# A change to a kernel

A Trainium2 kernel in Tile for eight cores. Each change is traced through the code before it is run; then its result is given, and at the end why.

## The inputs

From the reference program:

~~~python
D_MODEL = 1024
BATCH = 1
SEQ = 256
DEPTH = 4
GRID_W = 64
CTX_LEN = 256
N_MIXERS = 3
N_CONV_LAYERS = (DEPTH + 2) // 3
N_SSM_LAYERS = (DEPTH + 1) // 3
N_ATTN_LAYERS = DEPTH // 3
DEEPNORM_ALPHA = (2 * DEPTH) ** 0.25
DEEPNORM_BETA = (8 * DEPTH) ** -0.25
LN_EPS = 1e-5
RMS_EPS = 1e-6
CONV_WIDTH = 31
SSM_D_INNER = 2 * D_MODEL
SSM_HEAD_DIM = 64
SSM_HEADS = SSM_D_INNER // SSM_HEAD_DIM
SSM_GROUPS = 8
SSM_HPG = SSM_HEADS // SSM_GROUPS
SSM_STATE = 128
SSM_CONV_WIDTH = 5
SSM_CHUNK = 128
SSM_BC = SSM_GROUPS * SSM_STATE
SSM_XBC = SSM_D_INNER + 2 * SSM_BC
SSM_IN = SSM_D_INNER + SSM_XBC + 2 * SSM_HEADS
ATTN_HEAD_DIM = 64
ATTN_HEADS = D_MODEL // ATTN_HEAD_DIM
ATTN_KV_HEADS = 4
ATTN_Q_PER_KV = ATTN_HEADS // ATTN_KV_HEADS
ATTN_QKV = (ATTN_HEADS + 2 * ATTN_KV_HEADS) * ATTN_HEAD_DIM
ATTN_BLOCK = 128
ROPE_THETA = 10000.0
FFN_HIDDEN = -(-8 * D_MODEL // (3 * 256)) * 256
F32 = jnp.float32
kernel_name = "hybrid_conv_ssd_gqa_diffusion_trunk"
~~~

The reference program's inputs, by name, type and shape, before any split over the cores:

~~~text
x: bfloat16 [1, 256, 1024]
c: bfloat16 [1, 1024]
ctx: bfloat16 [1, 256, 1024]
c_ctx: bfloat16 [1024]
ada_w: bfloat16 [4, 1024, 6144]
ada_b: bfloat16 [4, 6144]
ln_mix_g: bfloat16 [4, 1024]
ln_mix_b: bfloat16 [4, 1024]
ln_ffn_g: bfloat16 [4, 1024]
ln_ffn_b: bfloat16 [4, 1024]
ffn_w1: bfloat16 [4, 1024, 2816]
ffn_w3: bfloat16 [4, 1024, 2816]
ffn_w2: bfloat16 [4, 2816, 1024]
conv_pw1_w: bfloat16 [2, 1024, 2048]
conv_pw1_b: bfloat16 [2, 2048]
conv_dw_w: bfloat16 [2, 31, 1024]
conv_dw_b: bfloat16 [2, 1024]
conv_norm_g: bfloat16 [2, 1024]
conv_norm_b: bfloat16 [2, 1024]
conv_pw2_w: bfloat16 [2, 1024, 1024]
conv_pw2_b: bfloat16 [2, 1024]
ssm_in_w: bfloat16 [1, 1024, 6208]
ssm_conv_w: bfloat16 [1, 5, 4096]
ssm_conv_b: bfloat16 [1, 4096]
ssm_a_log: bfloat16 [1, 64]
ssm_dt_bias: bfloat16 [1, 64]
ssm_d: bfloat16 [1, 32]
ssm_norm_g: bfloat16 [1, 2048]
ssm_out_w: bfloat16 [1, 2048, 1024]
attn_qkv_w: bfloat16 [1, 1024, 1536]
attn_q_norm: bfloat16 [1, 64]
attn_k_norm: bfloat16 [1, 64]
attn_out_w: bfloat16 [1, 1024, 1024]
~~~

## The kernel

This version passes the check below. Parts that the changes do not touch are left out, as marked.

~~~python
import numpy as np
import ml_dtypes
from concourse import mybir, bass
BF = mybir.dt.bfloat16
F32 = mybir.dt.float32
HF = mybir.dt.float16
ACT = mybir.ActivationFunctionType
OP = mybir.AluOpType
AX = mybir.AxisListType
G = [list(range(8))]
ALL = ("core_a", "core_b", "hbm")
ALPHA = 8.0 ** 0.25
LN_EPS = 1e-5
RMS_EPS = 1e-6
FT = (128, 128, 96)
def input_shard_spec():
    return {
        "x": (None, ALL, None),
        "ctx": (None, ALL, None),
        "ada_w": (None, None, ALL),
        "ada_b": (None, ALL),
        "ffn_w1": (None, None, ALL),
# ... lines 23 to 33 left out
def kernel(tc, ins, outs):
    nc = tc.nc
    V, S, P, T, D = nc.vector, nc.scalar, nc.gpsimd, nc.tensor, nc.sync
# ... lines 37 to 39 left out
    with tc.sbuf_pool(name="const", bufs=1) as cp, tc.sbuf_pool(name="wt", bufs=1) as wp, \
            tc.sbuf_pool(name="xch", bufs=1) as xp, tc.sbuf_pool(name="work", bufs=1) as kp, \
            tc.sbuf_pool(name="ada", bufs=3) as ap_, \
            tc.psum_pool(name="mm", bufs=5) as pm, tc.psum_pool(name="sm", bufs=3) as psm:
        def mm(dt=F32, n=512, p=128):
            return pm.tile([p, n], dt, name="mmps", tag="mm")
        def sm(dt=F32, n=512, p=128):
            return psm.tile([p, n], dt, name="smps", tag="sm")
        def cst(arr, name, dt=BF, eng=D):
            arr = np.ascontiguousarray(arr)
            a = arr.astype(ml_dtypes.bfloat16) if dt == BF else arr.astype(np.float32)
            h = nc.inline_tensor(a, name="c_" + name)
            t = cp.tile(list(a.shape), dt, name=name)
            eng.dma_start(out=t[:], in_=h[:])
            return t
        eye = np.eye(128)
        tri = np.triu(np.ones((128, 128)))
        blk = np.zeros((128, 128))
        blk[0:64, 0:64] = blk[64:, 64:] = 1.0 / 64
        dsel = np.zeros((128, 256))
        for hd in range(4):
            dsel[hd, (hd // 2) * 128 + 64 * (hd % 2):(hd // 2) * 128 + 64 * (hd % 2) + 64] = 1.0
        isel = np.zeros((128, 16))
        for r in range(8):
            for q in (0, 32, 64):
                isel[q + r, r] = 1.0
                isel[q + r, 8 + r] = -1.0
        ident = cst(eye, "ident", eng=S)
        idh = cp.tile([128, 128], HF, name="idh")
        V.tensor_copy(idh[:], ident[:])
        def rows_T(name, parts, n, eng=D, zero=False):
            st = kp.tile([128, 128], BF, name=name + "_r", tag="rowsT", bufs=4)
            if zero:
                V.memset(st[:], 0.0)
            for r0, cnt, src, *cs in parts:
                dst = st[r0:r0 + cnt, cs[0]:cs[1]] if cs else st[r0:r0 + cnt, :]
                if len(cs) > 2:
                    dst = dst.rearrange("o (d f) -> o d f", d=2)
                eng.dma_start(out=dst, in_=src)
            ps = sm(BF)
            T.transpose(ps[:, 0:n], st[0:n, :], ident[0:n, 0:n])
            t = cp.tile([128, n], F32, name=name)
            V.tensor_copy(t[:], ps[:, 0:n])
            return t
        cT = rows_T("cT", [
            (0, 8, ins["c_ctx"][:].rearrange("(k p) -> k p", p=128)),
            (8, 8, ins["c"][0, :].rearrange("(k p) -> k p", p=128)),
            (16, 24, ins["ada_b"][:, :].rearrange("l (j p) -> (l j) p", p=128)),
        ], 40)
        chain = []
        def big(out, in_):
            ins_ = D.dma_start(out=out, in_=in_).ins
            if len(chain) >= 2:
                tc.add_manual_dep(ins_, chain[-2].name, mybir.DependencyInfo(mybir.DependencyClass.Sync, mybir.DependencyReason.DATA),
                                  reason="short queue")
            chain.append(ins_)
        adaw = {}
        def load_ada(i):
            src = ins["ada_w"][i].rearrange("(k p) c -> p k c", p=128)
            for hf in range(2):
                t = ap_.tile([128, 8, 384], BF, name="adaw", tag="adaw")
                big(out=t[:], in_=src[:, :, hf * 384:(hf + 1) * 384])
                adaw[i, hf] = t
        pw1, pw2, w1, w3, w2 = {}, {}, {}, {}, {}
        def load_conv(j):
            t = wp.tile([128, 8, 256], BF, name=f"pw1_{j}", tag="pw1")
            src = ins["conv_pw1_w"][j].rearrange("(k p) c -> p k c", p=128)
            big(out=t[:, :, 0:128], in_=src[:, :, ds(pid * 128, 128)])
            big(out=t[:, :, 128:256], in_=src[:, :, ds(pid * 128 + 1024, 128)])
            pw1[j] = t
            t = wp.tile([128, 8, 128], BF, name=f"pw2_{j}", tag="pw2")
            big(out=t[:], in_=ins["conv_pw2_w"][j].rearrange("(k p) c -> p k c", p=128))
            pw2[j] = t
        def load_ffn(i):
            for d, nm in ((w1, "ffn_w1"), (w3, "ffn_w3")):
                t = wp.tile([128, 8, 352], BF, name=f"{nm}_{i}", tag=nm, bufs=2)
                big(out=t[:], in_=ins[nm][i].rearrange("(k p) c -> p k c", p=128))
                d[i] = t
            t = wp.tile([128, 3, 1024], BF, name=f"w2_{i}", tag="w2", bufs=2)
            src = ins["ffn_w2"][i]
            big(out=t[:, 0:2, :], in_=src[0:256, :].rearrange("(k p) c -> p k c", p=128))
            big(out=t[0:96, 2, :], in_=src[256:352, :])
            w2[i] = t
        hcur = {}
        X0 = {}
        for s, nm in ((0, "ctx"), (1, "x")):
            xr = kp.tile([32, 1024], BF, name="xr", tag=f"zs{s}")
            S.dma_start(out=xr[:], in_=ins[nm][0, :, :])
            ps = sm(BF)
            for k in range(8):
                T.transpose(ps[:, k * 32:(k + 1) * 32], xr[:, k * 128:(k + 1) * 128], ident[0:32, 0:32])
            xb = kp.tile([128, 256], BF, name=f"xb{s}", tag=f"y2{s}")
            V.tensor_copy(xb[:], ps[:, 0:256])
            h = kp.tile([128, 8, 32], F32, name=f"h{s}", tag=f"h{s}", bufs=2)
            V.tensor_copy(h[:].rearrange("p a b -> p (a b)"), ps[:, 0:256])
            hcur[s] = h
            t = xp.tile([128, 8, 256], BF, name=f"X{s}", tag=f"aa_R{s}")
            with tc.collective(replica_groups=G, shared_outs=[t[:]], sems=1, stream=s) as cc:
                inc = cc.remote_dma_broadcast_einops(t[:], xb[:], remote_sem=cc.sems[0], repeat="R p f -> S p R f")
                cc.wait_inc(cc.sems[0], inc, acquire=[t[:]])
            X0[s] = t
        load_ada(0)
        cA = cst(np.concatenate([np.full((128, 128), 1.0 / 1024), np.where(tri > 0, 0.0, -1e30), np.where(tri.T > 0, 0.0, -1e30),
                                 np.full((128, 128), 1.0 / 256), blk, dsel, isel], axis=1), "cA", eng=S)
        ones_ln, nmf, nmb = cA[:, 0:128], cA[:, 128:256], cA[:, 256:384]
        ones256, ones64, dsel, isel = cA[:, 384:512], cA[:, 512:640], cA[:, 640:896], cA[0:72, 896:912]
        load_conv(0)
        dww = rows_T("dww", [
            (0, 62, ins["conv_dw_w"][:, :, :].rearrange("l t c -> (l t) c")),
            (62, 2, ins["conv_dw_b"][:, :]),
            (64, 2, ins["conv_pw2_b"][:, :]),
            (66, 2, ins["conv_pw1_b"][:, ds(pid * 128, 128)]),
            (68, 2, ins["conv_pw1_b"][:, ds(pid * 128 + 1024, 128)]),
        ], 70, eng=S)
        lnv = rows_T("lnv", [
            (0, 32, ins["ln_mix_g"][:, :].rearrange("l (k p) -> (l k) p", p=128)),
            (32, 32, ins["ln_mix_b"][:, :].rearrange("l (k p) -> (l k) p", p=128)),
            (64, 32, ins["ln_ffn_g"][:, :].rearrange("l (k p) -> (l k) p", p=128)),
            (96, 32, ins["ln_ffn_b"][:, :].rearrange("l (k p) -> (l k) p", p=128)),
        ], 128, eng=S)
        eye8 = nc.inline_tensor(np.eye(8, dtype=np.float32), name="c_eye8")
        sel8 = cp.tile([128, 8], F32, name="sel8")
        S.dma_start(out=sel8[:], in_=eye8[ds(pid, 1), :].broadcast_to([128, 8]))
        scw = ins["ssm_conv_w"][0]
        scb = ins["ssm_conv_b"][0]
        sv_parts = [
            (0, 16, ins["conv_norm_g"][:, :].rearrange("l (k p) -> (l k) p", p=128)),
            (16, 16, ins["conv_norm_b"][:, :].rearrange("l (k p) -> (l k) p", p=128)),
        ]
        sv_parts += [
            (32, 5, scw[:, ds(pid * 256, 128)]), (37, 5, scw[:, ds(pid * 256 + 128, 128)]),
            (42, 5, scw[:, ds(pid * 128 + 2048, 128)]), (47, 5, scw[:, ds(pid * 128 + 3072, 128)]),
            (52, 2, scb[ds(pid * 256, 256)].rearrange("(k p) -> k p", p=128)),
# ... lines 173 to 176 left out
        ]
        for r0, nm in ((58, "ssm_a_log"), (59, "ssm_dt_bias")):
            sv_parts.append((r0, 1, ins[nm][0:1, :].rearrange("o (d f) -> o d f", d=2)[:, :, ds(pid * 4, 4)], 0, 8, 2))
        for r0, nm in ((61, "attn_q_norm"), (62, "attn_k_norm")):
            sv_parts.append((r0, 1, ins[nm][0:1, :].unsqueeze(1).broadcast_to([1, 2, 64]), 0, 128, 2))
        sv = rows_T("sv", sv_parts, 63, eng=P, zero=True)
        alog, dtbf, qkg = sv[0:8, 58:59], sv[0:8, 59:60], sv[:, 61:63]
        dcb = cp.tile([4, 1], BF, name="dcb")
        V.tensor_copy(dcb[:], sv[0:4, 60:61])
        ps = sm()
        for t_ in range(2):
            T.matmul(ps[:, t_:t_ + 1], lhsT=dsel[0:4, t_ * 128:t_ * 128 + 128], rhs=dcb[:], start=True, stop=True)
        dcol = cp.tile([128, 2], F32, name="dcol")
        V.tensor_copy(dcol[:], ps[:, 0:2])
        aneg = cp.tile([8, 1], F32, name="aneg")
        S.activation(aneg[:], alog, ACT.Exp)
        V.tensor_scalar(aneg[:], aneg[:], -1.0, None, OP.mult)
        load_ada(1)
        load_ffn(0)
        wz = wp.tile([128, 8, 768], BF, name="wz", tag="wz")
        wdt = wp.tile([128, 8, 8], BF, name="wdt")
        wo_s = wp.tile([128, 2, 1024], BF, name="wo_s")
# ... lines 199 to 202 left out
        big(out=wz[:, :, 640:768], in_=src[:, :, ds(pid * 128 + 5120, 128)])
        big(out=wdt[:, :, 0:4], in_=src[:, :, ds(pid * 4 + 6144, 4)])
        big(out=wdt[:, :, 4:8], in_=src[:, :, ds(pid * 4 + 6176, 4)])
        sgn = cst(np.stack([np.repeat([1.0, -1.0], 4), np.repeat([0.0, 1.0], 4)], axis=1), "sgn", F32, eng=S)
        I8 = cst(np.eye(8), "I8", F32, eng=S)
        big(out=wo_s[:], in_=ins["ssm_out_w"][0].rearrange("(k p) c -> p k c", p=128))
        load_ada(2)
        load_ffn(1)
        wq = wp.tile([128, 8, 320], BF, name="wq")
        src = ins["attn_qkv_w"][0].rearrange("(k p) c -> p k c", p=128)
        kvh = pid // 2
# ... lines 214 to 216 left out
        big(out=wq[:, :, 256:320], in_=src[:, :, ds(kvh * 64 + 1280, 64)])
        pr = np.zeros((128, 128))
        for i in range(64):
            pr[2 * i + 1, 2 * i] = -1.0
            pr[2 * i, 2 * i + 1] = 1.0
        tok = np.arange(256)
        inv = (10000.0 ** (-np.arange(0, 32, 2, dtype=np.float32) / 32)).astype(np.float32)
        ang = np.concatenate([(tok // 64)[:, None] * inv, (tok % 64)[:, None] * inv], axis=1).astype(np.float32)
        ang = np.repeat(ang, 2, axis=1).T
        cF = cst(np.concatenate([pr, np.tile(np.cos(ang), (2, 1)), np.tile(np.sin(ang), (2, 1))], axis=1), "cF", F32)
        prot, cosT, sinT = cF[:, 0:128], cF[:, 128:384], cF[:, 384:640]
        wo_a = wp.tile([128, 8, 128], BF, name="wo_a")
        big(out=wo_a[:], in_=ins["attn_out_w"][0].rearrange("(k p) c -> p k c", p=128))
        load_ada(3)
        load_ffn(2)
        load_conv(1)
        load_ffn(3)
        eps_rms = cp.tile([128, 1], F32, name="eps_rms")
        V.memset(eps_rms[:], RMS_EPS)
        eps_ln = cp.tile([128, 1], F32, name="eps_ln")
        V.memset(eps_ln[:], LN_EPS)
        one_c = cp.tile([128, 1], F32, name="one_c")
        V.memset(one_c[:], 1.0)
        def bc(dst, src_, pat, mode, stream):
            with tc.collective(replica_groups=G, shared_outs=[dst[:]], sems=1, stream=stream) as cc:
                (recv,) = cc.sems
                inc = cc.remote_dma_broadcast_einops(dst[:], src_[:], remote_sem=recv, **{mode: pat})
                cc.wait_inc(recv, inc, acquire=[dst[:]])
        def allgather(src_, shape, dt, tag, stream):
            dst = xp.tile([shape[0], 8] + shape[1:], dt, name="ag_" + tag, tag="ag_" + tag)
            d2 = dst if len(shape) == 2 else None
            bc(dst, src_, "R p f -> S p R f", "repeat", stream)
            return dst
        def a2a(src_, f, tag, stream):
            dst = xp.tile([128, 8, f], HF, name="aa_" + tag, tag="aa_" + tag)
            bc(dst, src_, "R p S f -> S p R f", "rearrange", stream)
            return dst
        lng = {("m", i): (lnv[:, 8 * i:8 * i + 8], lnv[:, 32 + 8 * i:40 + 8 * i]) for i in range(4)}
        lng.update({("f", i): (lnv[:, 64 + 8 * i:72 + 8 * i], lnv[:, 96 + 8 * i:104 + 8 * i]) for i in range(4)})
        silc = cp.tile([128, 8, 2], HF, name="silc")
        for s in range(2):
            S.activation(silc[:, :, s], cT[:, 8 * s:8 * s + 8], ACT.Silu)
        M, GB, nonlocal_sc = {}, {}, {}
        def ada(i):
            ps = sm()
            for j in range(6):
                for k in range(8):
                    T.matmul(ps[:, 2 * j:2 * j + 2], lhsT=adaw[i, j // 3][:, k, (j % 3) * 128:(j % 3 + 1) * 128],
                             rhs=silc[:, k, :], start=(k == 0), stop=(k == 7))
            mine = cp.tile([128, 12], F32, name=f"adm{i}")
            V.tensor_tensor(mine[:].rearrange("p (j s) -> p j s", s=2), ps[:, 0:12].rearrange("p (j s) -> p j s", s=2),
                            cT[:, 16 + 6 * i:22 + 6 * i].unsqueeze(2).broadcast_to([128, 6, 2]), OP.add)
            m = cp.tile([128, 8, 12], F32, name=f"mod{i}")
            bc(m, mine, "R p f -> S p R f", "repeat", "ada")
            M[i] = m[:].rearrange("p r (j s) -> p (r j) s", s=2)
            prep(i)
        def mq(i, q, s):
            return M[i][:, q * 8:(q + 1) * 8, s]
        def prep(i):
            nonlocal_sc[i] = sc = cp.tile([128, 96], F32, name=f"sc{i}")
            V.tensor_scalar(sc[:], M[i].rearrange("p a s -> p (a s)"), 1.0, None, OP.add)
            for q, key in ((0, ("f", i - 1)), (3, ("m", i))):
                if key[1] < 0:
                    continue
                g, b = lng[key]
                t = cp.tile([128, 2, 16], F32, name=f"gb{q}{i}")
                scq = sc[:, q * 16 + 16:q * 16 + 32].rearrange("p (c s) -> p c s", s=2)
                tg, tb_ = (t[:, z, :].rearrange("p (c s) -> p c s", s=2) for z in range(2))
                V.tensor_tensor(tg, scq, g.unsqueeze(2).broadcast_to([128, 8, 2]), OP.mult)
                V.tensor_tensor(tb_, scq, b.unsqueeze(2).broadcast_to([128, 8, 2]), OP.mult)
                V.tensor_tensor(tb_, tb_, M[i][:, q * 8:q * 8 + 8, :], OP.add)
                GB[key] = (tg, tb_)
        def gown(key, i, s):
            t = cp.tile([128, 8], F32, name="go_" + key)
            o = cp.tile([128, 1], F32, name="gr_" + key)
            V.tensor_tensor(t[:], mq(i, 2, s), sel8[:], OP.mult)
            V.tensor_reduce(o[:], t[:], AX.X, OP.add)
            return o
        def bt(ap):
            return ap.unsqueeze(2).broadcast_to([128, 8, 32])
        def bk(ap):
            return ap.unsqueeze(1).broadcast_to([128, 8, 32])
        scr = cp.tile([128, 1], F32, name="scr")
        def table(f):
            S.activation(scr[:], one_c[:], f)
        def stats(r16, r, s):
            sq = kp.tile([128, 8, 32], BF, name="st", tag=f"st{s}")
            S.activation(sq[:], r16[:], ACT.Square)
            ps = sm()
            for k in range(8):
                T.matmul(ps[:, 0:32], lhsT=ones_ln, rhs=r16[:, k, :], start=(k == 0), stop=(k == 7))
            for k in range(8):
                T.matmul(ps[:, 32:64], lhsT=ones_ln, rhs=sq[:, k, :], start=(k == 0), stop=(k == 7))
            var = kp.tile([128, 32], F32, name="var", tag=f"var{s}")
            m2 = kp.tile([128, 32], F32, name="m2", tag=f"m2{s}")
            d = kp.tile([128, 8, 32], F32, name="d", tag=f"d{s}")
            S.activation(m2[:], ps[:, 0:32], ACT.Square)
            V.tensor_tensor(d[:], r[:], bk(ps[:, 0:32]), OP.subtract)
            V.tensor_tensor(var[:], ps[:, 32:64], m2[:], OP.subtract)
            V.tensor_scalar(var[:], var[:], 0.0, None, OP.max)
            S.activation(var[:], var[:], ACT.Ln, bias=eps_ln[:])
            S.activation(var[:], var[:], ACT.Exp, scale=-0.5)
            return d, var
        def post(s, y, lg, GBt, last=False):
            hf = hcur[s][:].rearrange("p a b -> p (a b)")
            r16 = kp.tile([128, 8, 32], HF, name="r16", tag=f"r16{s}")
            r = kp.tile([128, 8, 32], F32, name="r", tag=f"r{s}")
            V.scalar_tensor_tensor(r16[:].rearrange("p a b -> p (a b)"), hf, ALPHA, y, OP.mult, OP.add)
            V.scalar_tensor_tensor(r[:].rearrange("p a b -> p (a b)"), hf, ALPHA, y, OP.mult, OP.add)
            d, rstd = stats(r16, r, s)
            table(ACT.Silu)
            g, b = lng[lg]
            if last:
                h = kp.tile([128, 8, 32], BF, name="hb", tag="hb")
                V.tensor_tensor(r[:], d[:], bt(g), OP.mult)
                V.tensor_tensor(r[:], r[:], bk(rstd[:]), OP.mult)
                V.tensor_tensor(h[:], r[:], bt(b), OP.add)
                return h
            u = kp.tile([128, 8, 32], HF, name="u", tag=f"u{s}", bufs=2)
            V.tensor_tensor(r[:], d[:], bt(GBt[0]), OP.mult)
            V.tensor_tensor(r[:], r[:], bk(rstd[:]), OP.mult)
            V.tensor_tensor(u[:], r[:], bt(GBt[1]), OP.add)
            U = ag_u(u, s)
            h = kp.tile([128, 8, 32], F32, name=f"h{s}", tag=f"h{s}", bufs=2)
            V.tensor_tensor(d[:], d[:], bk(rstd[:]), OP.mult)
            V.tensor_tensor(d[:], d[:], bt(g), OP.mult)
            V.tensor_tensor(h[:], d[:], bt(b), OP.add)
            hcur[s] = h
            return U
        def ag_u(u, s):
            dst = xp.tile([128, 8, 256], HF, name=f"U{s}", tag=f"U{s}")
            bc(dst, u[:].rearrange("p a b -> p (a b)"), "R p f -> S p R f", "repeat", s)
            return dst
        def rhs_k(U, k):
            return U[:, :, k * 32:(k + 1) * 32]
        def v3(ap):
            return ap.rearrange("p (a b) -> p a b", b=32)
        def reduce_rs(R):
            ps = mm()
            for c in range(8):
                T.matmul(ps[:, 0:256], lhsT=idh[:], rhs=R[:, c, :], start=(c == 0), stop=(c == 7))
            return ps[:, 0:256]
        def rowpar(s, ktiles, gate):
            Y = xp.tile([128, 8, 8, 32], HF, name=f"Y{s}", tag=f"Y{s}")
            for c in range(8):
                ps = mm()
                n = len(ktiles)
                for q, (lf, rh) in enumerate(ktiles):
                    T.matmul(ps[:, 0:256], lhsT=lf(c), rhs=rh, start=(q == 0), stop=(q == n - 1))
                if c % 2:
                    S.activation(Y[:, :, c, :], v3(ps[:, 0:256]), ACT.Copy, scale=gate[:, c:c + 1])
                else:
                    V.tensor_scalar(Y[:, :, c, :], v3(ps[:, 0:256]), gate[:, c:c + 1], None, OP.mult)
            return a2a(Y[:].rearrange("p s c t -> p s (c t)"), 256, f"R{s}", s)
        def gate_tile(key, i, q, s):
            return mq(i, q, s)
        def ffn(s, i, U):
            hid = kp.tile([128, 3, 256], HF, name="hid", tag=f"hid{s}")
            for m in range(3):
                n = FT[m]
                p1, p3 = mm(), mm()
                for w, p in ((w1[i], p1), (w3[i], p3)):
                    for k in range(8):
# ... lines 380 to 383 left out
                sl = kp.tile([128, 256], HF, name="sl", tag=f"sl{s}", bufs=2)
                S.activation(sl[0:n, :], p1[0:n, 0:256], ACT.Silu)
                V.tensor_tensor(hid[0:n, m, :], sl[0:n, :], p3[0:n, 0:256], OP.mult)
            kt = [(lambda c, m=m: w2[i][0:FT[m], m, c * 128:(c + 1) * 128], hid[0:FT[m], m, :]) for m in range(3)]
            R = rowpar(s, kt, gate_tile(f"f{i}{s}", i, 5, s))
            yield
            table(ACT.Ln)
            return reduce_rs(R)
        diag = {}
        def build_diag(j):
            t = wp.tile([128, 31, 128], BF, name="diag", tag="diag")
            for tp in range(31):
                V.tensor_scalar(t[:, tp, :], ident[:], dww[:, j * 31 + tp:j * 31 + tp + 1], 0.5, OP.mult, OP.mult)
            diag[j] = t
        def conv(s, i, U):
            j = i // 3
            pg, pa = mm(), mm()
            for o, p in ((128, pg), (0, pa)):
                for k in range(8):
                    T.matmul(v3(p[:, 0:256]), lhsT=pw1[j][:, k, o:o + 128], rhs=rhs_k(U, k), start=(k == 0), stop=(k == 7))
            hb = kp.tile([128, 1], F32, name="hbias", tag=f"hbias{s}")
            V.tensor_scalar(hb[:], dww[:, 68 + j:69 + j], 0.5, None, OP.mult)
            th = kp.tile([128, 256], F32, name="th", tag=f"th{s}")
            S.activation(th[:], pg[:, 0:256], ACT.Tanh, bias=hb[:], scale=0.5)
            av = kp.tile([128, 256], F32, name="av", tag=f"av{s}")
            V.tensor_scalar(av[:], pa[:, 0:256], dww[:, 66 + j:67 + j], None, OP.add)
            vp = kp.tile([128, 286], HF, name="vp", tag=f"vp{s}")
            V.memset(vp[:, 0:15], 0.0)
            V.memset(vp[:, 271:286], 0.0)
            V.scalar_tensor_tensor(vp[:, 15:271], th[:], 1.0, av[:], OP.add, OP.mult)
            yield
            pc = mm()
            for tp in range(31):
                T.matmul(pc[:, 0:256], lhsT=diag[j][:, tp, :], rhs=vp[:, tp:tp + 256], start=(tp == 0), stop=(tp == 30))
            y1 = kp.tile([128, 8, 32], HF, name="y1", tag=f"y1{s}")
            V.tensor_scalar(y1[:].rearrange("p a b -> p (a b)"), pc[:, 0:256], dww[:, 62 + j:63 + j], None, OP.add)
            R1 = a2a(y1[:], 32, f"R1{s}", s)
            yield
            table(ACT.Ln)
            d, rstd = stats(R1, R1, s)
            table(ACT.Silu)
            V.tensor_tensor(d[:], d[:], bt(sv[:, 8 * j:8 * j + 8]), OP.mult)
            V.tensor_tensor(d[:], d[:], bk(rstd[:]), OP.mult)
            V.tensor_tensor(d[:], d[:], bt(sv[:, 16 + 8 * j:24 + 8 * j]), OP.add)
            wn = kp.tile([128, 8, 32], HF, name="wn", tag=f"wn{s}")
            S.activation(wn[:], d[:], ACT.Silu)
            W = ag_u(wn, s)
            yield
            po = mm()
            for k in range(8):
                T.matmul(v3(po[:, 0:256]), lhsT=pw2[j][:, k, :], rhs=rhs_k(W, k), start=(k == 0), stop=(k == 7))
            go = gown(f"{i}{s}", i, s)
            y2 = kp.tile([128, 8, 32], HF, name="y2", tag=f"y2{s}")
            V.tensor_scalar(y2[:].rearrange("p a b -> p (a b)"), po[:, 0:256], dww[:, 64 + j:65 + j], go[:], OP.add, OP.mult)
            R2 = a2a(y2[:], 32, f"R2{s}", s)
            yield
            table(ACT.Ln)
            return R2[:].rearrange("p a b -> p (a b)")
        sdiag = wp.tile([128, 20, 128], BF, name="sdiag")
        cum3s = []
        for s in range(2):
            t = cp.tile([72, 256], BF, name=f"cum3{s}")
# ... lines 446 to 448 left out
        def ssm(s, U):
            zs = kp.tile([128, 2, 256], HF, name="zs", tag=f"zs{s}")
            xp_ = kp.tile([128, 4, 260], HF, name="xpad", tag=f"xpad{s}")
            V.memset(xp_[:, :, 0:2], 0.0)
            V.memset(xp_[:, :, 258:260], 0.0)
            pd = mm()
            for k in range(8):
                T.matmul(v3(pd[0:8, 0:256]), lhsT=wdt[:, k, :], rhs=rhs_k(U, k), start=(k == 0), stop=(k == 7))
# ... lines 457 to 467 left out
            xbc = kp.tile([128, 4, 256], HF, name="xbc", tag=f"xbc{s}")
# ... lines 469 to 474 left out
            dt = kp.tile([8, 256], F32, name="dt", tag=f"th{s}")
            e = kp.tile([8, 256], F32, name="dte", tag=f"av{s}")
# ... lines 477 to 481 left out
            dta = kp.tile([8, 256], F32, name="dta", tag=f"d{s}")
            V.tensor_scalar(dta[:], dt[:], aneg[:], None, OP.mult)
            cum = kp.tile([8, 256], F32, name="cum", tag=f"r{s}")
            V.tensor_tensor_scan(cum[:], dta[:], dta[:], 0.0, OP.add, OP.bypass)
            ce = kp.tile([8, 2], F32, name="ce", tag=f"ce{s}")
# ... lines 487 to 495 left out
            tk = kp.tile([128, 2, 2, 8], F32, name="tk", tag=f"tk{s}")
# ... lines 497 to 508 left out
            xt = kp.tile([128, 2, 256], HF, name="xt", tag=f"xt{s}")
# ... lines 510 to 514 left out
            xd = kp.tile([128, 2, 2, 256], HF, name="xd", tag=f"xd{s}")
# ... lines 516 to 519 left out
            cb = kp.tile([128, 2, 384], BF, name="cb", tag=f"cb{s}")
# ... lines 521 to 527 left out
            if s == 0:
                btk = kp.tile([128, 2, 128], HF, name="btk", tag="btk")
# ... lines 530 to 533 left out
                for dr in range(2):
                    xw = kp.tile([128, 2, 256], HF, name="xw", tag="cs", bufs=2)
# ... lines 536 to 541 left out
                    hT = cp.tile([128, 256], HF, name=f"hT{dr}")
# ... lines 543 to 545 left out
            g2 = kp.tile([128, 2, 256], F32, name="g2", tag=f"g2{s}")
            sq = kp.tile([128, 2, 256], BF, name="sq", tag=f"sq{s}")
            def expand(hd):
# ... lines 549 to 551 left out
                for dr in range(2):
# ... lines 553 to 565 left out
                    L = kp.tile([128, 384], HF, name="L", tag="L", bufs=2)
                    S.activation(L[:], pe[:, 0:384], ACT.Exp)
                    mt = kp.tile([128, 384], BF, name="mt", tag="mt", bufs=4)
# ... lines 569 to 571 left out
                if s == 1:
                    ec = kp.tile([128, 2, 256], HF, name="ec", tag="ec", bufs=2)
                    S.activation(ec[:].rearrange("p a b -> p (a b)"), pc[:], ACT.Exp)
                    cs = kp.tile([128, 2, 256], HF, name="cs", tag="cs", bufs=2)
# ... lines 576 to 580 left out
            for hd in range(5):
                mats = expand(hd) if hd < 4 else None
                if pend is not None:
# ... lines 584 to 587 left out
                    for q, (lh, rh, i0, n) in enumerate(pend):
                        T.matmul(py[rows, i0:i0 + n], lhsT=lh, rhs=rh, start=(q == 0), stop=(q == len(pend) - 1),
                                 skip_group_check=True)
                    if h0 % 2 == 1:
                        t_ = h0 // 2
                        V.scalar_tensor_tensor(g2[:, t_, :], xbc[:, t_, :], dcol[:, t_:t_ + 1], py[:, 0:256], OP.mult, OP.add)
                        V.tensor_tensor(g2[:, t_, :], g2[:, t_, :], zs[:, t_, :], OP.mult)
                        S.activation(sq[:, t_, :], g2[:, t_, :], ACT.Square)
                pend = mats
                if hd in (1, 2):
                    yield
            yield
            pr_ = mm()
            for t_ in range(2):
                T.matmul(pr_[:, 0:256], lhsT=ones256[:], rhs=sq[:, t_, :], start=(t_ == 0), stop=(t_ == 1))
            rs = kp.tile([128, 256], F32, name="rs", tag="rs")
            S.activation(rs[:], pr_[:, 0:256], ACT.Ln, bias=eps_rms[:])
            S.activation(rs[:], rs[:], ACT.Exp, scale=-0.5)
            gn = kp.tile([128, 2, 256], HF, name="gn", tag=f"xt{s}")
            for t_ in range(2):
                V.scalar_tensor_tensor(gn[:, t_, :], g2[:, t_, :], sv[:, 56 + t_:57 + t_], rs[:], OP.mult, OP.mult)
            kt = [(lambda c, m=m: wo_s[:, m, c * 128:(c + 1) * 128], gn[:, m, :]) for m in range(2)]
            R = rowpar(s, kt, gate_tile(f"s{s}", 1, 2, s))
            yield
            table(ACT.Ln)
            return reduce_rs(R)
        kT = cp.tile([128, 512], HF, name="kT")
        vt = cp.tile([128, 4, 64], HF, name="vt")
        ones_h = cp.tile([128, 64], BF, name="ones_h")
        V.memset(ones_h[:], 1.0)
        def rms_rope(ps, gcol, rope, dst):
            sq_ = kp.tile([128, 256], BF, name="asq", tag="asq")
            S.activation(sq_[:], ps[:, 0:256], ACT.Square)
            p = mm()
            T.matmul(p[:, 0:256], lhsT=ones64[:], rhs=sq_[:], start=True, stop=True)
            rs = kp.tile([128, 256], F32, name="ars", tag="rs")
            S.activation(rs[:], p[:, 0:256], ACT.Ln, bias=eps_rms[:])
            S.activation(rs[:], rs[:], ACT.Exp, scale=-0.5)
            if not rope:
                V.scalar_tensor_tensor(dst, ps[:, 0:256], qkg[:, gcol:gcol + 1], rs[:], OP.mult, OP.mult)
                return
            kn = kp.tile([128, 256], F32, name="kn", tag="th0")
            V.scalar_tensor_tensor(kn[:], ps[:, 0:256], qkg[:, gcol:gcol + 1], rs[:], OP.mult, OP.mult)
            p2 = mm()
            T.matmul(p2[:, 0:256], lhsT=prot[:], rhs=kn[:], start=True, stop=True)
            t1 = kp.tile([128, 256], F32, name="rt1", tag="th1")
            V.tensor_tensor(t1[:], kn[:], cosT[:], OP.mult)
            t2 = kp.tile([128, 256], F32, name="rt2", tag="av0")
            V.tensor_tensor(t2[:], p2[:, 0:256], sinT[:], OP.mult)
            V.tensor_tensor(dst, t1[:], t2[:], OP.add)
        def attn_kv(s, U):
            pk = mm()
# ... lines 640 to 645 left out
            vT = kp.tile([64, 256], HF, name="vT", tag="vT")
# ... lines 647 to 651 left out
        def attn_q(U):
# ... lines 653 to 655 left out
            qT = kp.tile([128, 256], HF, name="qT", tag="qT")
# ... lines 657 to 666 left out
            for hd in range(2):
                pT = kp.tile([128, 4, 256], HF, name="pT", tag="pT", bufs=2)
                pTs.append(pT)
                for qt in range(2):
                    p = pss[2 * hd + qt]
                    mx = kp.tile([128, 1], F32, name="mx", tag="mx", bufs=2)
                    V.tensor_reduce(mx[:], p[:], AX.X, OP.max)
                    V.tensor_scalar(mx[:], mx[:], -0.125, None, OP.mult)
                    pb = kp.tile([128, 512], HF, name="pb", tag="ec", bufs=2)
# ... lines 676 to 687 left out
            rd = kp.tile([128, 256], F32, name="rd", tag="rs")
            V.reciprocal(rd[:], pd_[:, 0:256])
            o = kp.tile([128, 256], HF, name="o", tag="o")
            V.tensor_tensor(o[:], po[:, 0:256], rd[:], OP.mult)
            O = xp.tile([128, 8, 256], HF, name="U1", tag="U1")
            bc(O, o[:], "R p f -> S p R f", "repeat", 1)
            yield
            pf = mm()
            for k in range(8):
                T.matmul(pf[:, 0:256], lhsT=wo_a[:, k, :], rhs=O[:, k, :], start=(k == 0), stop=(k == 7))
            go = gown("2a", 2, 1)
            y2 = kp.tile([128, 8, 32], HF, name="y2", tag="y21")
            V.tensor_scalar(y2[:].rearrange("p a b -> p (a b)"), pf[:, 0:256], go[:], None, OP.mult)
            R2 = a2a(y2[:], 32, "R21", 1)
            yield
            table(ACT.Ln)
            return R2[:].rearrange("p a b -> p (a b)")
        def mix_post(s, i, y):
            return post(s, y, ("m", i), [t[:, :, s] for t in GB["m", i]])
        def ffn_post(s, i, y):
            if i == 3:
                return post(s, y, ("f", 3), None, last=True)
            return post(s, y, ("f", i), [t[:, :, s] for t in GB["f", i]])
        def first_u(s):
            U = xp.tile([128, 8, 256], HF, name=f"U{s}", tag=f"U{s}")
            for k in range(8):
                o_, i_ = U[:, :, k * 32:(k + 1) * 32], X0[s][:, :, k * 32:(k + 1) * 32]
                sc, sh = nonlocal_sc[0][:, 16 + 2 * k + s:17 + 2 * k + s], M[0][:, k, s:s + 1]
                if k % 2:
                    S.activation(o_, i_, ACT.Identity, scale=sc, bias=sh)
                else:
                    V.tensor_scalar(o_, i_, sc, sh, OP.mult, OP.add)
            return U
        def trunk(s):
            U = first_u(s)
            y = yield from conv(s, 0, U)
            U = mix_post(s, 0, y)
            yield
            y = yield from ffn(s, 0, U)
            U = ffn_post(s, 0, y)
            yield
            y = yield from ssm(s, U)
            U = mix_post(s, 1, y)
            yield
            y = yield from ffn(s, 1, U)
            U = ffn_post(s, 1, y)
            yield
            attn_kv(s, U)
            if s == 0:
                return
            y = yield from attn_q(U)
            U = mix_post(1, 2, y)
            yield
            y = yield from ffn(1, 2, U)
            U = ffn_post(1, 2, y)
            yield
            y = yield from conv(1, 3, U)
            U = mix_post(1, 3, y)
            yield
            y = yield from ffn(1, 3, U)
            return ffn_post(1, 3, y)
        sd = lambda m, tp: V.tensor_scalar(sdiag[:, m * 5 + tp, :], ident[:], sv[:, 32 + m * 5 + tp:33 + m * 5 + tp], None, OP.mult)
        extra = {
            4: [lambda: ada(1)],
            6: [lambda m=m, tp=tp: sd(m, tp) for m in range(4) for tp in range(5)],
            16: [lambda: ada(2)],
            24: [lambda: ada(3)],
            25: [lambda: build_diag(1)],
        }
        with tc.manual_schedule(engines={mybir.EngineType.PE, mybir.EngineType.SP}):
            ada(0)
            build_diag(0)
            live = {0: trunk(0), 1: trunk(1)}
            n, hb = 0, None
            while live:
                for s in (0, 1):
                    if s not in live:
                        continue
                    try:
                        next(live[s])
                    except StopIteration as e_:
                        del live[s]
                        hb = e_.value
                n += 1
                for f in extra.get(n, ()):
                    f()
        fin = kp.tile([128, 256], BF, name="fin", tag="wn1")
        ps = sm(BF)
        for k in range(8):
            T.transpose(ps[32 * (k // 2):32 * (k // 2) + 32, (k % 2) * 128:(k % 2) * 128 + 128], hb[:, k, :], ident[:])
        V.tensor_copy(fin[:], ps[:, 0:256])
        og = xp.tile([128, 8, 256], BF, name="og", tag="U1")
# ... lines 780 to 784 left out
~~~

## The check

Each version is built for the chip and then run in the instruction-level simulator with its race detector on. The run must end, and the outputs must be finite and agree with the reference within bounds. A version can fail by a data race, a semaphore race, a deadlock, NaN or inf, wrong values, a read of memory that it has not written, or a refusal by the build. The simulator fills memory that was never written with NaN and refuses most reads of bytes that still belong to an earlier tile. Tile gives a tile its slot at its first write; tiles of one tag take their slots in the order in which the code first writes them, while other ready work may be reordered; a deadlock over slots is found when the kernel is built.

## Change 1, to the kernel above

~~~diff
--- before.py
+++ after.py
@@ -40,7 +40,8 @@
     with tc.sbuf_pool(name="const", bufs=1) as cp, tc.sbuf_pool(name="wt", bufs=1) as wp, \
             tc.sbuf_pool(name="xch", bufs=1) as xp, tc.sbuf_pool(name="work", bufs=1) as kp, \
             tc.sbuf_pool(name="ada", bufs=3) as ap_, \
-            tc.psum_pool(name="mm", bufs=5) as pm, tc.psum_pool(name="sm", bufs=3) as psm:
+            tc.psum_pool(name="mm", bufs=5) as pm, tc.psum_pool(name="sm", bufs=3) as psm, \
+            tc.manual_schedule(engines={mybir.EngineType.PE, mybir.EngineType.SP, mybir.EngineType.Activation}):
         def mm(dt=F32, n=512, p=128):
             return pm.tile([p, n], dt, name="mmps", tag="mm")
         def sm(dt=F32, n=512, p=128):
@@ -76,11 +77,18 @@
                 if len(cs) > 2:
                     dst = dst.rearrange("o (d f) -> o d f", d=2)
                 eng.dma_start(out=dst, in_=src)
-            ps = sm(BF)
-            T.transpose(ps[:, 0:n], st[0:n, :], ident[0:n, 0:n])
             t = cp.tile([128, n], F32, name=name)
-            V.tensor_copy(t[:], ps[:, 0:n])
+            def fin():
+                ps = sm(BF)
+                T.transpose(ps[:, 0:n], st[0:n, :], ident[0:n, 0:n])
+                V.tensor_copy(t[:], ps[:, 0:n])
+            finish[name] = fin
             return t
+        finish = {}
+        xrs = {}
+        for s, nm in ((0, "ctx"), (1, "x")):
+            xrs[s] = kp.tile([32, 1024], BF, name="xr", tag=f"zs{s}")
+            S.dma_start(out=xrs[s][:], in_=ins[nm][0, :, :])
         cT = rows_T("cT", [
             (0, 8, ins["c_ctx"][:].rearrange("(k p) -> k p", p=128)),
             (8, 8, ins["c"][0, :].rearrange("(k p) -> k p", p=128)),
@@ -120,11 +128,16 @@
             big(out=t[:, 0:2, :], in_=src[0:256, :].rearrange("(k p) c -> p k c", p=128))
             big(out=t[0:96, 2, :], in_=src[256:352, :])
             w2[i] = t
+        load_ada(0)
+        load_conv(0)
         hcur = {}
         X0 = {}
-        for s, nm in ((0, "ctx"), (1, "x")):
-            xr = kp.tile([32, 1024], BF, name="xr", tag=f"zs{s}")
-            S.dma_start(out=xr[:], in_=ins[nm][0, :, :])
+        finish["cT"]()
+        silc = cp.tile([128, 8, 2], HF, name="silc")
+        for s in range(2):
+            S.activation(silc[:, :, s], cT[:, 8 * s:8 * s + 8], ACT.Silu)
+        for s in range(2):
+            xr = xrs[s]
             ps = sm(BF)
             for k in range(8):
                 T.transpose(ps[:, k * 32:(k + 1) * 32], xr[:, k * 128:(k + 1) * 128], ident[0:32, 0:32])
@@ -138,19 +151,19 @@
                 inc = cc.remote_dma_broadcast_einops(t[:], xb[:], remote_sem=cc.sems[0], repeat="R p f -> S p R f")
                 cc.wait_inc(cc.sems[0], inc, acquire=[t[:]])
             X0[s] = t
-        load_ada(0)
-        cA = cst(np.concatenate([np.full((128, 128), 1.0 / 1024), np.where(tri > 0, 0.0, -1e30), np.where(tri.T > 0, 0.0, -1e30),
-                                 np.full((128, 128), 1.0 / 256), blk, dsel, isel], axis=1), "cA", eng=S)
-        ones_ln, nmf, nmb = cA[:, 0:128], cA[:, 128:256], cA[:, 256:384]
-        ones256, ones64, dsel, isel = cA[:, 384:512], cA[:, 512:640], cA[:, 640:896], cA[0:72, 896:912]
-        load_conv(0)
         dww = rows_T("dww", [
             (0, 62, ins["conv_dw_w"][:, :, :].rearrange("l t c -> (l t) c")),
             (62, 2, ins["conv_dw_b"][:, :]),
             (64, 2, ins["conv_pw2_b"][:, :]),
             (66, 2, ins["conv_pw1_b"][:, ds(pid * 128, 128)]),
             (68, 2, ins["conv_pw1_b"][:, ds(pid * 128 + 1024, 128)]),
-        ], 70, eng=S)
+            (70, 16, ins["conv_norm_g"][:, :].rearrange("l (k p) -> (l k) p", p=128)),
+            (86, 16, ins["conv_norm_b"][:, :].rearrange("l (k p) -> (l k) p", p=128)),
+        ], 102, eng=S)
+        cA = cst(np.concatenate([np.full((128, 128), 1.0 / 1024), np.where(tri > 0, 0.0, -1e30), np.where(tri.T > 0, 0.0, -1e30),
+                                 np.full((128, 128), 1.0 / 256), blk, dsel, isel], axis=1), "cA", eng=S)
+        ones_ln, nmf, nmb = cA[:, 0:128], cA[:, 128:256], cA[:, 256:384]
+        ones256, ones64, dsel, isel = cA[:, 384:512], cA[:, 512:640], cA[:, 640:896], cA[0:72, 896:912]
         lnv = rows_T("lnv", [
             (0, 32, ins["ln_mix_g"][:, :].rearrange("l (k p) -> (l k) p", p=128)),
             (32, 32, ins["ln_mix_b"][:, :].rearrange("l (k p) -> (l k) p", p=128)),
@@ -160,13 +173,11 @@
         eye8 = nc.inline_tensor(np.eye(8, dtype=np.float32), name="c_eye8")
         sel8 = cp.tile([128, 8], F32, name="sel8")
         S.dma_start(out=sel8[:], in_=eye8[ds(pid, 1), :].broadcast_to([128, 8]))
+        load_ada(1)
+        load_ffn(0)
         scw = ins["ssm_conv_w"][0]
         scb = ins["ssm_conv_b"][0]
         sv_parts = [
-            (0, 16, ins["conv_norm_g"][:, :].rearrange("l (k p) -> (l k) p", p=128)),
-            (16, 16, ins["conv_norm_b"][:, :].rearrange("l (k p) -> (l k) p", p=128)),
-        ]
-        sv_parts += [
             (32, 5, scw[:, ds(pid * 256, 128)]), (37, 5, scw[:, ds(pid * 256 + 128, 128)]),
             (42, 5, scw[:, ds(pid * 128 + 2048, 128)]), (47, 5, scw[:, ds(pid * 128 + 3072, 128)]),
             (52, 2, scb[ds(pid * 256, 256)].rearrange("(k p) -> k p", p=128)),
@@ -179,20 +190,22 @@
             sv_parts.append((r0, 1, ins[nm][0:1, :].rearrange("o (d f) -> o d f", d=2)[:, :, ds(pid * 4, 4)], 0, 8, 2))
         for r0, nm in ((61, "attn_q_norm"), (62, "attn_k_norm")):
             sv_parts.append((r0, 1, ins[nm][0:1, :].unsqueeze(1).broadcast_to([1, 2, 64]), 0, 128, 2))
-        sv = rows_T("sv", sv_parts, 63, eng=P, zero=True)
+        sv = rows_T("sv", sv_parts, 63, zero=True)
+        sgn = cst(np.stack([np.repeat([1.0, -1.0], 4), np.repeat([0.0, 1.0], 4)], axis=1), "sgn", F32)
+        I8 = cst(np.eye(8), "I8", F32)
         alog, dtbf, qkg = sv[0:8, 58:59], sv[0:8, 59:60], sv[:, 61:63]
         dcb = cp.tile([4, 1], BF, name="dcb")
-        V.tensor_copy(dcb[:], sv[0:4, 60:61])
-        ps = sm()
-        for t_ in range(2):
-            T.matmul(ps[:, t_:t_ + 1], lhsT=dsel[0:4, t_ * 128:t_ * 128 + 128], rhs=dcb[:], start=True, stop=True)
         dcol = cp.tile([128, 2], F32, name="dcol")
-        V.tensor_copy(dcol[:], ps[:, 0:2])
         aneg = cp.tile([8, 1], F32, name="aneg")
-        S.activation(aneg[:], alog, ACT.Exp)
-        V.tensor_scalar(aneg[:], aneg[:], -1.0, None, OP.mult)
-        load_ada(1)
-        load_ffn(0)
+        def prep_ssm():
+            finish["sv"]()
+            V.tensor_copy(dcb[:], sv[0:4, 60:61])
+            ps = sm()
+            for t_ in range(2):
+                T.matmul(ps[:, t_:t_ + 1], lhsT=dsel[0:4, t_ * 128:t_ * 128 + 128], rhs=dcb[:], start=True, stop=True)
+            V.tensor_copy(dcol[:], ps[:, 0:2])
+            S.activation(aneg[:], alog, ACT.Exp)
+            V.tensor_scalar(aneg[:], aneg[:], -1.0, None, OP.mult)
         wz = wp.tile([128, 8, 768], BF, name="wz", tag="wz")
         wdt = wp.tile([128, 8, 8], BF, name="wdt")
         wo_s = wp.tile([128, 2, 1024], BF, name="wo_s")
@@ -203,11 +216,9 @@
         big(out=wz[:, :, 640:768], in_=src[:, :, ds(pid * 128 + 5120, 128)])
         big(out=wdt[:, :, 0:4], in_=src[:, :, ds(pid * 4 + 6144, 4)])
         big(out=wdt[:, :, 4:8], in_=src[:, :, ds(pid * 4 + 6176, 4)])
-        sgn = cst(np.stack([np.repeat([1.0, -1.0], 4), np.repeat([0.0, 1.0], 4)], axis=1), "sgn", F32, eng=S)
-        I8 = cst(np.eye(8), "I8", F32, eng=S)
         big(out=wo_s[:], in_=ins["ssm_out_w"][0].rearrange("(k p) c -> p k c", p=128))
+        load_ffn(1)
         load_ada(2)
-        load_ffn(1)
         wq = wp.tile([128, 8, 320], BF, name="wq")
         src = ins["attn_qkv_w"][0].rearrange("(k p) c -> p k c", p=128)
         kvh = pid // 2
@@ -227,9 +238,9 @@
         prot, cosT, sinT = cF[:, 0:128], cF[:, 128:384], cF[:, 384:640]
         wo_a = wp.tile([128, 8, 128], BF, name="wo_a")
         big(out=wo_a[:], in_=ins["attn_out_w"][0].rearrange("(k p) c -> p k c", p=128))
-        load_ada(3)
         load_ffn(2)
         load_conv(1)
+        load_ada(3)
         load_ffn(3)
         eps_rms = cp.tile([128, 1], F32, name="eps_rms")
         V.memset(eps_rms[:], RMS_EPS)
@@ -253,9 +264,6 @@
             return dst
         lng = {("m", i): (lnv[:, 8 * i:8 * i + 8], lnv[:, 32 + 8 * i:40 + 8 * i]) for i in range(4)}
         lng.update({("f", i): (lnv[:, 64 + 8 * i:72 + 8 * i], lnv[:, 96 + 8 * i:104 + 8 * i]) for i in range(4)})
-        silc = cp.tile([128, 8, 2], HF, name="silc")
-        for s in range(2):
-            S.activation(silc[:, :, s], cT[:, 8 * s:8 * s + 8], ACT.Silu)
         M, GB, nonlocal_sc = {}, {}, {}
         def ada(i):
             ps = sm()
@@ -314,8 +322,7 @@
             V.tensor_tensor(d[:], r[:], bk(ps[:, 0:32]), OP.subtract)
             V.tensor_tensor(var[:], ps[:, 32:64], m2[:], OP.subtract)
             V.tensor_scalar(var[:], var[:], 0.0, None, OP.max)
-            S.activation(var[:], var[:], ACT.Ln, bias=eps_ln[:])
-            S.activation(var[:], var[:], ACT.Exp, scale=-0.5)
+            S.activation(var[:], var[:], ACT.Abs_reciprocal_sqrt, bias=eps_ln[:])
             return d, var
         def post(s, y, lg, GBt, last=False):
             hf = hcur[s][:].rearrange("p a b -> p (a b)")
@@ -387,7 +394,7 @@
             kt = [(lambda c, m=m: w2[i][0:FT[m], m, c * 128:(c + 1) * 128], hid[0:FT[m], m, :]) for m in range(3)]
             R = rowpar(s, kt, gate_tile(f"f{i}{s}", i, 5, s))
             yield
-            table(ACT.Ln)
+            table(ACT.Abs_reciprocal_sqrt)
             return reduce_rs(R)
         diag = {}
         def build_diag(j):
@@ -419,12 +426,12 @@
             V.tensor_scalar(y1[:].rearrange("p a b -> p (a b)"), pc[:, 0:256], dww[:, 62 + j:63 + j], None, OP.add)
             R1 = a2a(y1[:], 32, f"R1{s}", s)
             yield
-            table(ACT.Ln)
+            table(ACT.Abs_reciprocal_sqrt)
             d, rstd = stats(R1, R1, s)
             table(ACT.Silu)
-            V.tensor_tensor(d[:], d[:], bt(sv[:, 8 * j:8 * j + 8]), OP.mult)
+            V.tensor_tensor(d[:], d[:], bt(dww[:, 70 + 8 * j:78 + 8 * j]), OP.mult)
             V.tensor_tensor(d[:], d[:], bk(rstd[:]), OP.mult)
-            V.tensor_tensor(d[:], d[:], bt(sv[:, 16 + 8 * j:24 + 8 * j]), OP.add)
+            V.tensor_tensor(d[:], d[:], bt(dww[:, 86 + 8 * j:94 + 8 * j]), OP.add)
             wn = kp.tile([128, 8, 32], HF, name="wn", tag=f"wn{s}")
             S.activation(wn[:], d[:], ACT.Silu)
             W = ag_u(wn, s)
@@ -437,7 +444,7 @@
             V.tensor_scalar(y2[:].rearrange("p a b -> p (a b)"), po[:, 0:256], dww[:, 64 + j:65 + j], go[:], OP.add, OP.mult)
             R2 = a2a(y2[:], 32, f"R2{s}", s)
             yield
-            table(ACT.Ln)
+            table(ACT.Abs_reciprocal_sqrt)
             return R2[:].rearrange("p a b -> p (a b)")
         sdiag = wp.tile([128, 20, 128], BF, name="sdiag")
         cum3s = []
@@ -601,15 +608,14 @@
             for t_ in range(2):
                 T.matmul(pr_[:, 0:256], lhsT=ones256[:], rhs=sq[:, t_, :], start=(t_ == 0), stop=(t_ == 1))
             rs = kp.tile([128, 256], F32, name="rs", tag="rs")
-            S.activation(rs[:], pr_[:, 0:256], ACT.Ln, bias=eps_rms[:])
-            S.activation(rs[:], rs[:], ACT.Exp, scale=-0.5)
+            S.activation(rs[:], pr_[:, 0:256], ACT.Abs_reciprocal_sqrt, bias=eps_rms[:])
             gn = kp.tile([128, 2, 256], HF, name="gn", tag=f"xt{s}")
             for t_ in range(2):
                 V.scalar_tensor_tensor(gn[:, t_, :], g2[:, t_, :], sv[:, 56 + t_:57 + t_], rs[:], OP.mult, OP.mult)
             kt = [(lambda c, m=m: wo_s[:, m, c * 128:(c + 1) * 128], gn[:, m, :]) for m in range(2)]
             R = rowpar(s, kt, gate_tile(f"s{s}", 1, 2, s))
             yield
-            table(ACT.Ln)
+            table(ACT.Abs_reciprocal_sqrt)
             return reduce_rs(R)
         kT = cp.tile([128, 512], HF, name="kT")
         vt = cp.tile([128, 4, 64], HF, name="vt")
@@ -621,8 +627,7 @@
             p = mm()
             T.matmul(p[:, 0:256], lhsT=ones64[:], rhs=sq_[:], start=True, stop=True)
             rs = kp.tile([128, 256], F32, name="ars", tag="rs")
-            S.activation(rs[:], p[:, 0:256], ACT.Ln, bias=eps_rms[:])
-            S.activation(rs[:], rs[:], ACT.Exp, scale=-0.5)
+            S.activation(rs[:], p[:, 0:256], ACT.Abs_reciprocal_sqrt, bias=eps_rms[:])
             if not rope:
                 V.scalar_tensor_tensor(dst, ps[:, 0:256], qkg[:, gcol:gcol + 1], rs[:], OP.mult, OP.mult)
                 return
@@ -700,7 +705,7 @@
             V.tensor_scalar(y2[:].rearrange("p a b -> p (a b)"), pf[:, 0:256], go[:], None, OP.mult)
             R2 = a2a(y2[:], 32, "R21", 1)
             yield
-            table(ACT.Ln)
+            table(ACT.Abs_reciprocal_sqrt)
             return R2[:].rearrange("p a b -> p (a b)")
         def mix_post(s, i, y):
             return post(s, y, ("m", i), [t[:, :, s] for t in GB["m", i]])
@@ -748,20 +753,22 @@
             return ffn_post(1, 3, y)
         sd = lambda m, tp: V.tensor_scalar(sdiag[:, m * 5 + tp, :], ident[:], sv[:, 32 + m * 5 + tp:33 + m * 5 + tp], None, OP.mult)
         extra = {
-            4: [lambda: ada(1)],
-            6: [lambda m=m, tp=tp: sd(m, tp) for m in range(4) for tp in range(5)],
-            16: [lambda: ada(2)],
+            1: [finish["lnv"]],
+            3: [lambda: ada(1)],
+            6: [prep_ssm] + [lambda m=m, tp=tp: sd(m, tp) for m in range(4) for tp in range(5)],
+            15: [lambda: ada(2)],
             24: [lambda: ada(3)],
-            25: [lambda: build_diag(1)],
+            26: [lambda: build_diag(1)],
         }
-        with tc.manual_schedule(engines={mybir.EngineType.PE, mybir.EngineType.SP}):
+        if True:
             ada(0)
+            finish["dww"]()
             build_diag(0)
             live = {0: trunk(0), 1: trunk(1)}
             n, hb = 0, None
             while live:
                 for s in (0, 1):
-                    if s not in live:
+                    if s not in live or s > n:
                         continue
                     try:
                         next(live[s])
~~~

### Trace

1. The diff, hunk by hunk.
- Pools: `tc.manual_schedule` now covers the whole kernel and adds Activation to PE and SP.
- `rows_T`: the transpose into `sm(BF)` and the copy into `t` move into a closure `finish[name]`. `xr` loads move up (`zs0`, `zs1`).
- `load_ada(0)` and `load_conv(0)` move ahead of the X exchange. `finish["cT"]()` and `silc` move there too.
- `dww` grows to 102 rows, with conv_norm_g at 70 to 85 and conv_norm_b at 86 to 101. `cA` moves after it.
- `load_ada(1)` and `load_ffn(0)` move ahead of `sv`. `sv` loses rows 0 to 31 and moves to SP, as do `sgn` and `I8`. `prep_ssm` wraps `dcb`, `dcol` and `aneg`.
- `load_ffn(1)` goes before `load_ada(2)`; `load_ada(3)` goes after `load_conv(1)`.
- Each Ln plus Exp pair becomes `Abs_reciprocal_sqrt`, and so do the `table(ACT.Ln)` calls.
- `conv` reads `dww` columns 70+8j and 86+8j.
- `extra`: `finish["lnv"]` at 1, `ada(1)` at 3, `prep_ssm` at 6, `ada(2)` at 15, `build_diag(1)` at 26. `finish["dww"]()` follows `ada(0)`. Stream 1 starts one round later.

2. Does each deferred tile get its write before its first read? `cT` comes first. `finish["cT"]()` stands before the `silc` activations, and `ada` reads `cT[:, 16 + 6 * i:...]` later still. `ident` is written by `cst` before any `rows_T` call. That order is sound.

3. `dww`: the readers are `build_diag`, whose first call follows `finish["dww"]()`, and `conv`, which is reached by `next(live[0])` afterwards. Columns for j=0 are 70:78 and 86:94; for j=1 they are 78:86 and 94:102. Sixteen rows each are `(l k)` with k=8, so the norm vectors of layer j land there. Width 102 is within the 128 by 128 staging tile. Closed.

4. `sv`: the readers are `alog`, `dtbf`, `qkg`, `dcb`, the `sd` lambdas and the ssm weights. `alog` is only a view when created. Entry 6 runs `prep_ssm` first in its list, then the twenty `sd` calls. Stream 0 reaches ssm after conv's four yields, the mix yield, ffn's two yields and the post yield: eight pauses, so its ninth `next` enters ssm in round 9. Round 6 is earlier. Rows 0 to 31 of `st` are zeroed by `V.memset`, so the transpose over 63 rows reads no unwritten bytes there. Closed on the printed lines.

5. `lnv`: its only write is now the `V.tensor_copy(t[:], ps[:, 0:n])` inside `finish["lnv"]`. The only printed call is `1: [finish["lnv"]]`, run by `for f in extra.get(n, ())` after `n += 1`, thus at the end of the first round. Which reads come before that?
`lng` holds views: `("m", 0)` is `lnv[:, 0:8]` and `lnv[:, 32:40]`. The `if True:` block starts with `ada(0)`, and the last line of `ada` is `prep(i)`.

6. `prep(0)` by hand. The loop is `for q, key in ((0, ("f", i - 1)), (3, ("m", i)))`.
- First trip: key is ("f", -1), so `key[1] < 0` and it continues.
- Second trip: key is ("m", 0), so it does not continue. `g, b = lng[key]` yields `lnv[:, 0:8]` and `lnv[:, 32:40]`.
- It then issues `V.tensor_tensor(tg, scq, g.unsqueeze(2)..., OP.mult)` and the matching multiply by `b`.

Both read 8 fp32 columns of `lnv` on 128 partitions. At that point no instruction has been issued that writes `lnv`; the DMAs fill the staging tile `lnv_r`, not `lnv`.

7. Could the scheduler put the write first? Dependencies come from access history in the order of the code. The write at round 1 comes after the read, so at best it is a write after a read and is ordered behind it. VectorE is outside the manual set, but reordering of ready work does not turn a later write into the source of an earlier read. Moreover, the tile gets its slot at its first write, so `prep(0)` reads a tile that has none. In the old code `rows_T("lnv", ...)` did the copy inline, long before `ada(0)`; that is what the change removes. The suspicion stands. `prep(1)`, called from `ada(1)` in round 3, is after the write, so only `prep(0)` is exposed.

8. Remaining places: `adaw` slots. With 3 buffers, `load_ada(0)` takes two and `load_ada(1)` takes the third and waits on `adaw[0,0]`. SP stops there with the `sv` loads behind it. `ada(0)` needs only `cT`, `silc` and the first two tiles, so PE frees the slot. `load_ada(2)` waits for `adaw[0,1]` and `adaw[1,0]`, and the latter is released by `ada(1)` in round 3, whose loads precede it. `load_ada(3)` now sits behind `load_ffn(2)` and `load_conv(1)`; these wait for ffn 0 and conv 0 of both streams, all earlier on PE than `ada(3)` in round 24. No cycle is seen. ffn, ssm and attention have lines left out, so nothing is claimed there.

9. Stream delay: at n=0, `s > n` skips stream 1; from n=1 it runs. `live` keeps both keys, so no stream is lost, and stream 1 still ends last with `hb`. `rowsT` has four buffers for cT, dww, lnv and sv, so no staging reuse is needed.

10. `Abs_reciprocal_sqrt`: the input is a clamped variance or mean square plus eps, so positive. The Trainium skill's ScalarE activation page warns of accuracy issues for `Rsqrt` and `Reciprocal` but says nothing on this function. That is a possible doubt only.

11. Weighing: the read of `lnv` by `prep(0)` before any write is certain on every schedule and occurs near the start, ahead of any numerical question. If a slot existed its bytes would be NaN in the simulator, but the first fault is the read itself. The forecast is a failure by reading memory never written.

Verdict before the run: it reads memory that it has not written, or goes out of bounds (chance of passing: 3 in 100).

### Result

The version read memory that it had not written, or went out of bounds.

~~~text
concourse.bass_interp.WorkerFailure: Worker process crashed during simulation: 1 (exit code 1), 2 (exit code 1), 3 (exit code 1), 5 (exit code 1), 6 (exit code 1), 7 (exit code 1), 8 (exit code 1)
Worker 1 raised RuntimeError: Attempt to read data for sbuf tensor lnv_206 (id: 27) accessed memory that's uninitialized
(The other workers' errors are in this exception's `raised`, and on stderr.)
~~~

## Trying a fix

Steps 5 to 7 found it: `lnv_206` (id 27), refused in Worker 1, is the tile `lnv` that `prep(0)` reads too early. The other workers' errors are not shown. Moving only `prep(0)`'s `GB` products behind `finish["lnv"]` keeps that write deferred.

~~~diff
--- before.py
+++ after.py
@@ -284,4 +284,8 @@
             nonlocal_sc[i] = sc = cp.tile([128, 96], F32, name=f"sc{i}")
             V.tensor_scalar(sc[:], M[i].rearrange("p a s -> p (a s)"), 1.0, None, OP.add)
+            if i:
+                prep_gb(i)
+        def prep_gb(i):
+            sc = nonlocal_sc[i]
             for q, key in ((0, ("f", i - 1)), (3, ("m", i))):
                 if key[1] < 0:
@@ -754,5 +758,5 @@
         sd = lambda m, tp: V.tensor_scalar(sdiag[:, m * 5 + tp, :], ident[:], sv[:, 32 + m * 5 + tp:33 + m * 5 + tp], None, OP.mult)
         extra = {
-            1: [finish["lnv"]],
+            1: [finish["lnv"], lambda: prep_gb(0)],
             3: [lambda: ada(1)],
             6: [prep_ssm] + [lambda m=m, tp=tp: sd(m, tp) for m in range(4) for tp in range(5)],
~~~

Of what `ada(0)` makes, `first_u` needs only `nonlocal_sc[0]` and `M[0]`, still made there. `GB["m", 0]` is now made at the end of round 1; stream 0 first reads it in round 5, after conv's four yields. `prep(1)` in round 3 also follows the `lnv` write. No tile is added. The remaining risk is a fault that the early stop hid, such as the numbers from `Abs_reciprocal_sqrt` or a race in lines left out. Chance of passing: 83 in 100.

The patched version passed the check.

The run confirms that the order `finish["lnv"]`, then `prep_gb(0)`, cures the early read, and no second fault showed in the simulator; the patched version was not run on a chip. Nothing of the change is given up, and no wait on the `lnv` transpose is put in front of `ada(0)`. Another place would be a call of `finish["lnv"]()` before `ada(0)`, which gives up that deferral.

## Why change 1 failed

A read depends only on writes issued before it in program order, so a later copy can only be ordered behind it. Before the change `rows_T` copied inline, well ahead of `ada(0)`.

A chip would be harmed too: `GB["m", 0]` would be built from whatever bytes SBUF held, and `post` uses it for `u` after the first mixer.

The trace in hindsight. The forecast of failure was right. Steps 5 and 6 decided it, and both hold.

Step 7 overreaches in "`prep(0)` reads a tile that has none". The version was built, and the message reports a read of a placed sbuf tensor whose bytes were uninitialized. The ordering argument in the same step holds without that sentence.

The patched version keeps the `adaw` order, the stream delay and `Abs_reciprocal_sqrt`, and passed. The doubt of step 8, a deadlock over slots, is thus settled by the build, left-out lines included. That of step 10 is settled for the simulator only; accuracy on the chip stays open.

To carry over. When a change moves an inline write of a tile into a deferred closure, list every read of the tile, including reads through views stored in dictionaries and helpers called at the end of other functions. Check that the closure call stands before the first of them, or move every read that precedes the call behind it.
